# A change to a kernel

A Trainium2 kernel in Tile for eight cores. Each change is traced through the code before it is run; then its result is given, and at the end why.

## The inputs

From the reference program:

~~~python
D_MODEL = 1024
BATCH = 1
SEQ = 256
DEPTH = 1
SSM_WIDTH = D_MODEL // 2
SSM_GROUP = 16
SSM_GROUPS = SSM_WIDTH // SSM_GROUP
SSM_STATE = 64
DT_MIN = 1e-3
DT_MAX = 1e-1
ATTN_HEADS = 8
HEAD_DIM = 64
ATTN_WIDTH = ATTN_HEADS * HEAD_DIM
MOBA_BLOCK = 256
MOBA_TOPK = 3
Q_CHUNK = 16
D_FF = 4 * D_MODEL
RMS_EPS = 1e-6
NEG_INF = -1e30
IN_COLS = SSM_WIDTH + 3 * ATTN_WIDTH + 2 * D_MODEL
kernel_name = "hybrid_s5_moba_gated_block"
_drawn_inputs = setup_float32
def setup_float32(seed: int = 0) -> dict:
    key = jax.random.key(0)
    ks = jax.random.split(key, 24)
    f32 = jnp.float32
    def nrm(k, shape, scale):
        return jax.random.normal(k, shape, f32) * scale
    def gain(k):
        return 1.0 + 0.01 * jax.random.normal(k, (DEPTH, D_MODEL), f32)
    x = jax.random.normal(ks[0], (BATCH, SEQ, D_MODEL), f32)
    lam_re = -0.5 + 0.01 * jax.random.normal(ks[1], (DEPTH, SSM_GROUPS, SSM_STATE), f32)
    lam_im = (math.pi * jnp.arange(SSM_STATE, dtype=f32))[None, None, :] \
        + 0.01 * jax.random.normal(ks[2], (DEPTH, SSM_GROUPS, SSM_STATE), f32)
    log_dt = jax.random.uniform(ks[3], (DEPTH, SSM_GROUPS), f32,
                                minval=math.log(DT_MIN), maxval=math.log(DT_MAX))
    return {
        "x": x,
        "g_pre_mix": gain(ks[4]),
        "w_in": nrm(ks[5], (DEPTH, D_MODEL, IN_COLS), D_MODEL ** -0.5),
        "lam_re": lam_re,
        "lam_im": lam_im,
        "log_dt": log_dt,
        "b_re": nrm(ks[6], (DEPTH, SSM_GROUPS, SSM_STATE, SSM_GROUP), (2 * SSM_GROUP) ** -0.5),
        "b_im": nrm(ks[7], (DEPTH, SSM_GROUPS, SSM_STATE, SSM_GROUP), (2 * SSM_GROUP) ** -0.5),
        "c_re": nrm(ks[8], (DEPTH, SSM_GROUPS, SSM_GROUP, SSM_STATE), (2 * SSM_STATE) ** -0.5),
        "c_im": nrm(ks[9], (DEPTH, SSM_GROUPS, SSM_GROUP, SSM_STATE), (2 * SSM_STATE) ** -0.5),
        "d_skip": nrm(ks[10], (DEPTH, SSM_WIDTH), 1.0),
        "w_glu": nrm(ks[11], (DEPTH, SSM_WIDTH, SSM_WIDTH), SSM_WIDTH ** -0.5),
        "b_glu": nrm(ks[12], (DEPTH, SSM_WIDTH), 0.01),
        "w_branch_a": nrm(ks[13], (DEPTH, SSM_WIDTH, D_MODEL), SSM_WIDTH ** -0.5),
        "w_branch_b": nrm(ks[14], (DEPTH, ATTN_WIDTH, D_MODEL), ATTN_WIDTH ** -0.5),
        "w_out": nrm(ks[15], (DEPTH, D_MODEL, D_MODEL), D_MODEL ** -0.5),
        "g_post_mix": gain(ks[16]),
        "g_pre_ffn": gain(ks[17]),
        "w_ff1": nrm(ks[18], (DEPTH, D_MODEL, D_FF), D_MODEL ** -0.5),
        "w_ff2": nrm(ks[19], (DEPTH, D_FF, D_MODEL), D_FF ** -0.5),
        "g_post_ffn": gain(ks[20]),
    }
def setup_float32(seed=0):
    import zlib
    import numpy as np
    out = dict(_drawn_inputs(seed))
    spreads = {}
    factors = {'g_pre_mix': 5.971,
     'lam_re': 200.0,
     'b_glu': 62.422,
     'g_post_mix': 200.0,
     'g_pre_ffn': 200.0,
     'g_post_ffn': 200.0,
     'lam_im': 35.56,
     'log_dt': 40.056,
     'b_re': 50.28,
     'b_im': 50.416,
     'c_re': 50.008,
     'c_im': 49.168}
    for name, (base, spread) in spreads.items():
        noise = np.random.default_rng([zlib.crc32(name.encode()), seed]).standard_normal(out[name].shape)
        drawn = base * np.exp(spread * noise) if base else spread * noise
        out[name] = __import__('jax').numpy.asarray(drawn.astype(out[name].dtype))
    for name, factor in factors.items():
        out[name] = (out[name] * factor).astype(out[name].dtype)
    return out
def setup_inputs():
    return {k: jnp.asarray(v).astype(jnp.bfloat16) for k, v in setup_float32(0).items()}
~~~

## The kernel

This version passes the check below.

~~~python
import math
import concourse.bass as bass
from concourse import mybir
ALL = ("core_a", "core_b", "hbm")
BF = mybir.dt.bfloat16
F32 = mybir.dt.float32
F32R = mybir.dt.float32r
F16 = mybir.dt.float16
I32 = mybir.dt.int32
OP = mybir.AluOpType
ACTF = mybir.ActivationFunctionType
GROUP = [list(range(8))]
NEG = -1e30
EPS = 1e-6
MAGIC = 12582912.0
TWO_PI = 6.2831849
def input_shard_spec():
    cols = (None, None, ALL)
    return {
        "lam_re": (None, ALL, None),
        "lam_im": (None, ALL, None),
        "log_dt": (None, ALL),
        "b_re": (None, ALL, None, None),
        "b_im": (None, ALL, None, None),
        "c_re": (None, ALL, None, None),
        "c_im": (None, ALL, None, None),
        "d_skip": (None, ALL),
        "w_branch_a": cols,
        "w_branch_b": cols,
        "w_out": (None, ALL, None),
        "g_post_mix": (None, None),
        "w_ff1": cols,
        "w_ff2": (None, ALL, None),
    }
def kernel(tc, ins, outs):
    nc = tc.nc
    V, A, G, T, SP = nc.vector, nc.scalar, nc.gpsimd, nc.tensor, nc.sync
    out = outs[0][0]
    with (
        tc.sbuf_pool(name="sb", bufs=1) as sb,
        tc.psum_pool(name="ps", bufs=7) as psp,
        tc.psum_pool(name="pw", bufs=1) as pwp,
        tc.manual_schedule(),
    ):
        def bank(shape, dtype=F32, name="bank"):
            return psp.tile(shape, dtype, name=name, tag="bank")
        def t(shape, dtype=F32, name="t"):
            return sb.tile(shape, dtype, name=name, tag=name)
        def bc(ap, axis, shape):
            return ap.unsqueeze(axis).to_broadcast(shape)
        xn = t([128, 2, 1024], BF, "xn")
        xs = ins["x"][0].rearrange("(j t) d -> t j d", t=4)
        lr = t([128, 2], BF, "lr")
        li = t([128, 2], BF, "li")
        gpre_b = t([128, 8], BF, "gpre_b")
        ldt4 = t([128, 4], BF, "ldt4")
        bre = t([128, 2, 16], BF, "bre")
        bim = t([128, 2, 16], BF, "bim")
        A.preload_act_table(ACTF.Sin)
        cnat = t([64, 2, 64], BF, "cnat")
        SP.dma_start(out=xn[:, 0, :], in_=xs[0:2])
        SP.dma_start(out=xn[:, 1, :], in_=xs[2:4])
        A.dma_start(out=li[:], in_=ins["lam_im"][0].rearrange("(i g) p -> (g p) i", g=2))
        A.dma_start(out=lr[:], in_=ins["lam_re"][0].rearrange("(i g) p -> (g p) i", g=2))
        A.dma_start(out=bre[:], in_=ins["b_re"][0].rearrange("(i g) p h -> (g p) i h", g=2))
        A.dma_start(out=bim[:], in_=ins["b_im"][0].rearrange("(i g) p h -> (g p) i h", g=2))
        G.dma_start(out=ldt4[:], in_=ins["log_dt"][0:1].to_broadcast([128, 4]))
        G.dma_start(out=gpre_b[:], in_=ins["g_pre_mix"][0].rearrange("(p f) -> p f", f=8))
        pid = SP.partition_id()
        win = ins["w_in"][0].rearrange("(p f) (c n) -> p f c n", f=8, n=512)
        wqk = t([128, 8, 2, 64], BF, "wqk")
        wsv = t([128, 8, 2, 64], BF, "wsv")
        SP.dma_start(out=wsv[:], in_=win[:, :, 0:4:3, bass.ds(pid * 64, 64)])
        SP.dma_start(out=cnat[:, 0, :], in_=ins["c_re"][0].rearrange("g h p -> (g h) p"))
        SP.dma_start(out=cnat[:, 1, :], in_=ins["c_im"][0].rearrange("g h p -> (g h) p"))
        dsk_b = t([64, 1], BF, "dsk_b")
        SP.dma_start(out=dsk_b[:], in_=ins["d_skip"].rearrange("o c -> c o"))
        SP.dma_start(out=wqk[:], in_=win[:, :, 1:3, bass.ds(pid * 64, 64)])
        wing = ins["w_in"][0].rearrange("(p f) (c n) -> p f c n", f=8, n=1024)
        wg = t([128, 8, 2, 128], BF, "wg")
        SP.dma_start(out=wg[:], in_=wing[:, :, 2:4, bass.ds(pid * 128, 128)])
        wglu = t([128, 4, 512], BF, "wglu")
        SP.dma_start(out=wglu[:], in_=ins["w_glu"][0].rearrange("(p f) n -> p f n", f=4))
        bglu_b = t([128, 4], BF, "bglu_b")
        SP.dma_start(out=bglu_b[:], in_=ins["b_glu"][0].rearrange("(p f) -> p f", f=4))
        wbb = t([128, 4, 128], BF, "wbb")
        SP.dma_start(out=wbb[:], in_=ins["w_branch_b"][0].rearrange("(p f) n -> p f n", f=4))
        wba = t([128, 4, 128], BF, "wba")
        SP.dma_start(out=wba[:], in_=ins["w_branch_a"][0].rearrange("(p f) n -> p f n", f=4))
        wo = t([128, 1024], BF, "wo")
        SP.dma_start(out=wo[:], in_=ins["w_out"][0])
        xo = t([128, 256], BF, "xo")
        gmo = t([128, 256], BF, "gmo")
        gfo = t([128, 256], BF, "gfo")
        gms = ins["g_post_mix"][0].rearrange("(c f) -> c f", c=4).unsqueeze(0).to_broadcast([32, 4, 256])
        gfs = ins["g_post_ffn"][0].rearrange("(c f) -> c f", c=4).unsqueeze(0).to_broadcast([32, 4, 256])
        for a in range(2):
            SP.dma_start(
                out=xo[64 * a : 64 * a + 64, :],
                in_=ins["x"][0, bass.ds(pid * 16 + 128 * a, 16), :].rearrange("t (c f) -> (t c) f", c=4),
            )
        SP.dma_start(out=gmo[:], in_=gms)
        SP.dma_start(out=gfo[:], in_=gfs)
        gpf_b = t([128, 2, 4], BF, "gpf_b")
        for b in range(2):
            SP.dma_start(
                out=gpf_b[:, b, :], in_=ins["g_pre_ffn"][0].rearrange("(c b p) -> b p c", b=2, p=128)[b]
            )
        w1 = t([128, 4, 2, 512], BF, "w1")
        w1s = ins["w_ff1"][0].rearrange("(c b p) n -> b p c n", b=2, p=128)
        w2 = t([128, 4, 1024], BF, "w2")
        w2s = ins["w_ff2"][0].rearrange("(m p) n -> p m n", p=128)
        warm = t([128, 512], BF, "warm")
        V.memset(warm[:], 0.0)
        warm_ps = pwp.tile([128, 512], F32, name="warm_ps")
        def warmup(n, cols=256):
            for _ in range(n):
                T.matmul(warm_ps[:, 0:cols], warm[:, 0:128], warm[:, 0:cols], start=True, stop=True)
        warmup(20)
        ident = t([128, 128], BF, "ident")
        V.memset(ident[:], 1.0)
        G.affine_select(ident[:], ident[:], [[-1, 128]], OP.is_equal, 0.0, base=0, channel_multiplier=1)
        mneg = t([128, 2], F32, "mneg")
        V.memset(mneg[:], -0.5)
        ecst = t([128, 2], F32, "ecst")
        V.memset(ecst[:], math.e)
        hpi = t([128, 1], F32, "hpi")
        V.memset(hpi[:], math.pi / 2)
        pcol = t([128, 1], I32, "pcol")
        mv_i = t([128, 72], I32, "mv_i")
        krow = t([128, 256], I32, "krow")
        G.iota(pcol[:], [[0, 1]], base=0, channel_multiplier=1)
        G.iota(mv_i[:, 0:8], [[1, 8]], base=0, channel_multiplier=0)
        G.iota(mv_i[:, 8:72], [[4, 64]], base=0, channel_multiplier=0)
        G.iota(krow[:], [[1, 4], [4, 64]], base=0, channel_multiplier=0)
        ctb = t([128, 2, 192], BF, "ctb")
        G.memset(ctb[:], 0.0)
        mag = t([128, 5, 2], F32, "mag")
        V.memset(mag[:, 0, :], 1.0)
        st = t([128, 2, 2, 65], BF, "st")
        V.memset(st[:, :, :, 0:1], 0.0)
        rt = t([128, 2, 2, 64], F32, "rt")
        V.memset(rt[:, :, :, 0:1], 0.0)
        epsc = t([128, 2], F32, "epsc")
        V.memset(epsc[:, 0:1], EPS)
        pw = t([128, 2, 576], BF, "pw")
        V.memset(pw[:], 0.0)
        qw = t([128, 2, 576], BF, "qw")
        V.memset(qw[:], 0.0)
        identh = t([128, 128], F16, "identh")
        V.tensor_copy(identh[:], ident[:])
        qtok = t([128, 4], I32, "qtok")
        qtok_f = t([128, 4], F32, "qtok_f")
        V.tensor_scalar(qtok[:, 0:1], pcol[:], 63, 2, op0=OP.bitwise_and, op1=OP.logical_shift_left)
        V.tensor_scalar(qtok[:, 1:2], pcol[:], 6, None, op0=OP.logical_shift_right)
        V.tensor_scalar(qtok[:, 2:3], pcol[:], 16, None, op0=OP.bitwise_and)
        mv = t([128, 72], F32, "mv")
        V.tensor_copy(mv[:], mv_i[:])
        V.tensor_copy(qtok_f[:, 0:3], qtok[:, 0:3])
        cmask = t([128, 2], F32, "cmask")
        V.tensor_add(qtok_f[:, 0:1], qtok_f[:, 0:1], qtok_f[:, 1:2])
        V.tensor_scalar(cmask[:, 1:2], qtok_f[:, 2:3], 1.0 / 16, None, op0=OP.mult)
        V.tensor_scalar(qtok_f[:, 1:2], qtok_f[:, 0:1], 2.0, None, op0=OP.add)
        V.tensor_scalar(cmask[:, 0:1], cmask[:, 1:2], -1.0, 1.0, op0=OP.mult, op1=OP.add)
        ldt = t([128, 2], F32, "ldt")
        for g in range(2):
            V.tensor_copy(ldt[64 * g : 64 * g + 64, :], ldt4[64 * g : 64 * g + 64, g::2])
        def band(dst_name, src, width, msk):
            o_i = t([128, width], I32, dst_name + "_i")
            V.tensor_scalar(o_i[:], src, msk, None, op0=OP.bitwise_and)
            o_f = t([128, width], F32, dst_name)
            V.tensor_copy(o_f[:], o_i[:])
            return o_f
        dt = t([128, 2], F32, "dt")
        G.tensor_tensor(dt[:], ecst[:], ldt[:], OP.pow)
        limv = t([128, 2, 8], F32, "limv")
        for i in range(2):
            V.tensor_scalar(limv[:, i, :], mv[:, 0:8], li[:, i : i + 1], 1 / (2 * math.pi), op0=OP.mult, op1=OP.mult)
        d2 = t([128, 2], F32, "d2")
        V.tensor_mul(d2[:], li[:], li[:])
        mask = t([128, 2, 256], BF, "mask")
        for a in range(2):
            V.tensor_scalar(mask[:, a, :], krow[:], qtok_f[:, a : a + 1], NEG, op0=OP.is_gt, op1=OP.mult)
        ss = t([128, 2], F32, "ss")
        ms = t([128, 2], F32, "ms")
        rstd = t([128, 2], F32, "rstd")
        junk = t([128, 1024], BF, "junk")
        junk2 = t([128, 1024], BF, "junk2")
        A.activation(junk[:], xn[:, 0, :], ACTF.Square, accum_out=ss[:, 0:1])
        A.activation(junk2[:], xn[:, 1, :], ACTF.Square, accum_out=ss[:, 1:2])
        xs_ = t([128, 2, 1024], F16, "xs_")
        def mean(a):
            V.tensor_scalar(ms[:, a : a + 1], ss[:, a : a + 1], 1.0 / 1024, EPS, op0=OP.mult, op1=OP.add)
            G.tensor_tensor(rstd[:, a : a + 1], ms[:, a : a + 1], mneg[:, 0:1], OP.pow)
        def normed(a):
            V.tensor_scalar(xs_[:, a, :], xn[:, a, :], rstd[:, a : a + 1], None, op0=OP.mult)
        gpre = t([128, 8], F32, "gpre")
        args = t([128, 2, 8], F32, "args")
        V.tensor_mul(args[:], limv[:], bc(dt[:], 2, [128, 2, 8]))
        mean(0)
        ld = t([128, 2], F32, "ld")
        V.tensor_mul(ld[:], lr[:], dt[:])
        thd = t([128, 2], F32, "thd")
        V.scalar_tensor_tensor(thd[:], li[:], 1 / (2 * math.pi), dt[:], OP.mult, OP.mult)
        rns = t([128, 2, 8], F32, "rns")
        V.tensor_scalar(rns[:], args[:], MAGIC, MAGIC, op0=OP.add, op1=OP.subtract)
        den = t([128, 2], F32, "den")
        V.tensor_mul(den[:], lr[:], lr[:])
        V.tensor_sub(args[:], args[:], rns[:])
        V.tensor_add(den[:], den[:], d2[:])
        aabs = t([128, 2, 8], F32, "aabs")
        V.scalar_tensor_tensor(aabs[:], args[:], -1.0, args[:], OP.mult, OP.max)
        V.tensor_copy(gpre[:], gpre_b[:])
        rden = t([128, 2], F32, "rden")
        V.reciprocal(rden[:], den[:])
        G.tensor_tensor(mag[:, 1, :], ecst[:], ld[:], OP.pow)
        normed(0)
        mean(1)
        lrd = t([128, 2], F32, "lrd")
        lid = t([128, 2], F32, "lid")
        V.tensor_mul(lrd[:], lr[:], rden[:])
        V.tensor_mul(lid[:], li[:], rden[:])
        S3 = [128, 2, 16]
        bl = t([128, 2, 2, 16], F32, "bl")
        tm = t([128, 2, 2, 16], F32, "tm")
        V.tensor_mul(mag[:, 2, :], mag[:, 1, :], mag[:, 1, :])
        V.tensor_mul(bl[:, 0], bre[:], bc(lrd[:], 2, S3))
        V.tensor_mul(mag[:, 3:5, :], mag[:, 1:3, :], bc(mag[:, 2, :], 1, [128, 2, 2]))
        V.tensor_mul(tm[:, 0], bim[:], bc(lid[:], 2, S3))
        G.tensor_mul(bl[:, 1], bim[:], bc(lrd[:], 2, S3))
        G.tensor_mul(tm[:, 1], bre[:], bc(lid[:], 2, S3))
        G.tensor_sub(bl[:, 1], bl[:, 1], tm[:, 1])
        normed(1)
        V.tensor_add(bl[:, 0], bl[:, 0], tm[:, 0])
        xpa = bank([128, 4, 256], F16, "xpa")
        xpb = bank([128, 4, 256], F16, "xpb")
        xp = [xpa[:, k] for k in range(4)] + [xpb[:, k] for k in range(4)]
        for a in range(2):
            for k in (0, 4, 1, 5, 2, 6, 3, 7):
                T.transpose(xp[k][:, 128 * a : 128 * a + 128], xs_[:, a, k::8], identh[:])
            warmup(4, 128)
        trs = t([128, 2, 2, 8], F32, "trs")
        A.activation(trs[:, 0], args[:], ACTF.Sin, scale=TWO_PI)
        A.activation(trs[:, 1], aabs[:], ACTF.Sin, bias=hpi[:, 0:1], scale=-TWO_PI)
        xh = t([128, 8, 256], F16, "xh")
        def x_out(k, eng):
            if eng is A:
                A.activation(xh[:, k, :], xp[k], ACTF.Copy, scale=gpre[:, k : k + 1])
            else:
                V.tensor_scalar(xh[:, k, :], xp[k], gpre[:, k : k + 1], None, op0=OP.mult)
        arg0 = t([128, 2, 64], F32, "arg0")
        for i in range(2):
            A.activation(arg0[:, i, :], mv[:, 8:72], ACTF.Copy, scale=thd[:, i : i + 1])
        cexp = t([64, 2, 2, 64], BF, "cexp")
        for g in range(2):
            A.activation(cexp[:, :, g, :], cnat[:], ACTF.Copy, scale=cmask[0:64, g : g + 1])
        ct_ps = bank([128, 2, 64], BF, "ct_ps")
        for c in range(2):
            T.transpose(ct_ps[:, c, :], cexp[:, c].rearrange("p g q -> p (g q)"), ident[0:64, 0:64])
        ct = t([128, 2, 2, 32], F32, "ct")
        x_out(0, A)
        x_out(1, A)
        A.copy(ct[:, 0].rearrange("p i h -> p (i h)"), ct_ps[:, 0])
        A.mul(ct[:, 1].rearrange("p i h -> p (i h)"), ct_ps[:, 1], -1.0)
        x_out(2, A)
        x_out(3, A)
        ar = t([128, 2, 5], F32, "ar")
        ai = t([128, 2, 5], F32, "ai")
        wr = t([128, 2, 4], F32, "wr")
        wi = t([128, 2, 4], F32, "wi")
        magv = mag[:].rearrange("p m i -> p i m")
        V.tensor_mul(ar[:], magv, trs[:, 1, :, 0:5])
        V.tensor_mul(ai[:], magv, trs[:, 0, :, 0:5])
        V.tensor_sub(wr[:], ar[:, :, 1:5], ar[:, :, 0:4])
        V.tensor_sub(wi[:], ai[:, :, 1:5], ai[:, :, 0:4])
        S16 = [128, 2, 4, 16]
        tq = [t(S16, F32, f"tq{j}") for j in range(4)]
        b_r, b_i = bc(bl[:, 0], 2, S16), bc(bl[:, 1], 2, S16)
        w_r, w_i = bc(wr[:], 3, S16), bc(wi[:], 3, S16)
        def blk(tile_, c, lo, hi, off, width):
            v = tile_[lo:hi, c, :].rearrange("p (i s) -> p i s", i=2)[:, :, 0:256]
            return v.rearrange("p i (m x) -> p i m x", m=4)[:, :, :, off : off + width]
        def p_prod(c, eng):
            eng.tensor_tensor(tq[2 * c][:], w_r, (b_r, b_i)[c], OP.mult)
            eng.tensor_tensor(tq[2 * c + 1][:], w_i, (b_i, b_r)[c], OP.mult)
        def p_sum(c, eng):
            for g in range(2):
                lo, hi = 64 * g, 64 * g + 64
                eng.tensor_tensor(
                    blk(pw, c, lo, hi, 16 * g, 16),
                    tq[2 * c][lo:hi],
                    tq[2 * c + 1][lo:hi],
                    OP.subtract if c == 0 else OP.add,
                )
        arg = t([128, 2, 64], F32, "arg")
        rn2 = t([128, 2, 64], F32, "rn2")
        G.tensor_scalar(rn2[:], arg0[:], MAGIC, MAGIC, op0=OP.add, op1=OP.subtract)
        p_prod(1, G)
        G.tensor_sub(arg[:], arg0[:], rn2[:])
        p_prod(0, V)
        p_sum(0, V)
        x_out(4, V)
        x_out(5, V)
        p_sum(1, V)
        x_out(6, V)
        x_out(7, V)
        sv_ps = bank([64, 256], F32, "sv_ps")
        pT = t([64, 2, 2, 4, 128], BF, "pT")
        pt_ps = [bank([64, 2, 4, 128], BF, f"pt_ps{c}") for c in range(2)]
        qk_ps = bank([128, 256], F32, "qk_ps")
        def p_transpose(c):
            for i in range(2):
                for m in range(4):
                    b0 = 256 * i + 64 * m
                    T.transpose(pt_ps[c][:, i, m, :], pw[:, c, b0 : b0 + 64], ident[:])
        def sv_mm(ks):
            for k in ks:
                T.matmul(sv_ps[:], wsv[:, k, 0, :], xh[:, k, :], start=(k == 0), stop=(k == 7))
        sv_mm((0, 1))
        p_transpose(0)
        sv_mm((4, 2, 5))
        p_transpose(1)
        sv_mm((3, 6, 7))
        aabs2 = t([128, 2, 64], F32, "aabs2")
        cosb = t([128, 2, 64], F32, "cosb")
        sinb = t([128, 2, 64], F32, "sinb")
        A.copy(pT[:, 0], pt_ps[0][:])
        ub = t([64, 256], BF, "ub")
        A.copy(ub[:], sv_ps[:])
        A.activation(aabs2[:], arg[:], ACTF.Abs)
        A.activation(cosb[:], aabs2[:], ACTF.Sin, bias=hpi[:, 0:1], scale=-TWO_PI)
        A.activation(sinb[:], arg[:], ACTF.Sin, scale=TWO_PI)
        V.tensor_copy(pT[:, 1], pt_ps[1][:])
        for c in range(2):
            V.tensor_copy(ctb[:, c].rearrange("p (i s) -> p i s", i=2)[:, :, 0:32], ct[:, c])
        vvkw = bank([128, 512], F32, "vvkw")
        vv = vvkw[:, 0:256].rearrange("p (i c j) -> p i c j", i=2, c=2)
        kw_ps = vvkw[0:64, 256:512].rearrange("p (d n) -> p d n", d=4)
        for c in range(2):
            for i in range(2):
                for tau in range(4):
                    T.matmul(
                        vv[:, i, c, :],
                        pT[:, c, i, 3 - tau, :],
                        ub[:, 64 * tau : 64 * tau + 64],
                        start=(tau == 0),
                        stop=(tau == 3),
                    )
        for k in range(8):
            T.matmul(
                qk_ps[:], wqk[:, k].rearrange("p q c -> p (q c)"), xh[:, k, :], start=(k == 0), stop=(k == 7)
            )
        for c in range(2):
            G.tensor_copy(rt[:, :, c, 1:64], bc(mag[:, 4, :], 2, [128, 2, 63]))
        nai = t([128, 2, 4], F32, "nai")
        G.tensor_scalar(nai[:], ai[:, :, 1:5], -1.0, None, op0=OP.mult)
        dsk = t([64, 1], F32, "dsk")
        dskd = t([64, 64], BF, "dskd")
        G.tensor_copy(dsk[:], dsk_b[:])
        G.tensor_scalar(dskd[:], ident[0:64, 0:64], dsk[:, 0:1], None, op0=OP.mult)
        S4 = [128, 2, 4, 32]
        c_r, c_n = bc(ct[:, 0], 2, S4), bc(ct[:, 1], 2, S4)
        a_r1, a_i1, a_n1 = bc(ar[:, :, 1:5], 3, S4), bc(ai[:, :, 1:5], 3, S4), bc(nai[:], 3, S4)
        tz = [t(S4, F32, f"tz{j}") for j in range(4)]
        G.tensor_mul(tz[0][:], a_r1, c_r)
        G.tensor_mul(tz[1][:], a_i1, c_n)
        G.tensor_add(blk(qw, 0, 0, 128, 0, 32), tz[0][:], tz[1][:])
        G.tensor_mul(tz[2][:], a_r1, c_n)
        G.tensor_mul(tz[3][:], a_n1, c_r)
        G.tensor_add(blk(qw, 1, 0, 128, 0, 32), tz[2][:], tz[3][:])
        prow = t([128, 128], I32, "prow")
        G.iota(prow[:], [[1, 128]], base=0, channel_multiplier=0)
        t1 = t([128, 2, 2, 64], F32, "t1")
        t2 = t([128, 2, 2, 64], F32, "t2")
        V.tensor_mul(t1[:], vv, bc(cosb[:], 2, [128, 2, 2, 64]))
        V.tensor_mul(t2[:, :, 0, :], vv[:, :, 1, :], sinb[:])
        V.scalar_tensor_tensor(t2[:, :, 1, :], vv[:, :, 0, :], -1.0, sinb[:], OP.mult, OP.mult)
        V.tensor_add(t1[:], t1[:], t2[:])
        ws_ = t([128, 2, 2, 64], F32, "ws_")
        flat = lambda x: x[:].rearrange("p i c j -> p (i c j)")
        V.tensor_tensor_scan(flat(ws_), flat(rt), flat(t1), 0.0, OP.mult, OP.add)
        u1 = t([128, 2, 2, 64], F32, "u1")
        u2 = t([128, 2, 2, 64], F32, "u2")
        V.tensor_mul(u1[:], ws_[:], bc(cosb[:], 2, [128, 2, 2, 64]))
        V.tensor_mul(u2[:, :, 0, :], ws_[:, :, 1, :], sinb[:])
        V.scalar_tensor_tensor(u2[:, :, 1, :], ws_[:, :, 0, :], -1.0, sinb[:], OP.mult, OP.mult)
        V.tensor_sub(st[:, :, :, 1:65], u1[:], u2[:])
        for d in range(4):
            for j, (i, c) in enumerate(((0, 0), (0, 1), (1, 0), (1, 1))):
                T.matmul(
                    kw_ps[:, d, :],
                    pw[:, c, 256 * i + 64 * d : 256 * i + 64 * d + 64],
                    ctb[:, c, 64 * i : 64 * i + 64],
                    start=(j == 0),
                    stop=(j == 3 and d > 0),
                )
            if d == 0:
                T.matmul(kw_ps[:, 0, :], ident[0:64, 0:64], dskd[:], start=False, stop=True)
        qf = t([64, 256], F32R, "qf")
        kf = t([64, 256], F32R, "kf")
        vn = t([128, 2, 64], BF, "vn")
        kw = t([64, 4, 64], BF, "kw")
        gt = []
        A.copy(qf[:], qk_ps[0:64, :])
        A.copy(kf[:], qk_ps[64:128, :])
        A.copy(kw[:], kw_ps)
        A.preload_act_table(ACTF.Gelu_apprx_tanh)
        s_ps = []
        for a in range(2):
            s_ps.append(bank([128, 256], F32, f"s_ps{a}"))
            T.matmul(s_ps[a][:], ident[:], mask[:, a], start=True, stop=False)
            T.matmul(s_ps[a][:], qf[:, 128 * a : 128 * a + 128], kf[:], start=False, stop=True)
        def gate(q):
            g_ps = bank([128, 256], F32, "g_ps")
            for k in range(8):
                T.matmul(g_ps[:], wg[:, k, q, :], xh[:, k, :], start=(k == 0), stop=(k == 7))
            gh = t([128, 256], F32, f"gh{q}")
            A.activation(gh[:], g_ps[:], ACTF.Tanh, scale=0.5)
            gt.append(gh)
        y_ps = bank([64, 256], F32, "y_ps")
        for d in range(4):
            T.matmul(
                y_ps[:, 64 * d : 256],
                kw[:, d, :],
                ub[:, 0 : 256 - 64 * d],
                start=(d == 0),
                stop=True,
                skip_group_check=(d > 0),
            )
        v_ps = bank([128, 2, 64], F32, "v_ps")
        for a in range(2):
            for k in range(8):
                T.matmul(
                    v_ps[:, a, :], xh[:, k, 128 * a : 128 * a + 128], wsv[:, k, 1, :], start=(k == 0), stop=(k == 7)
                )
        A.copy(vn[:], v_ps[:])
        for tt in range(4):
            for i in range(2):
                for c in range(2):
                    T.matmul(
                        y_ps[:, 64 * tt : 64 * tt + 64],
                        qw[:, c, 256 * i + 64 * tt : 256 * i + 64 * tt + 64],
                        st[:, i, c, 0:64],
                        start=False,
                        stop=True,
                        skip_group_check=True,
                    )
        vall = t([128, 4, 256], BF, "vall")
        yball = t([128, 4, 256], BF, "yball")
        with tc.collective(replica_groups=GROUP, shared_outs=[vall[:], yball[:]], sems=2) as cc:
            rv, ry = cc.sems
            vs = t([64, 256], BF, "vs")
            A.activation(vs[:], y_ps[:], ACTF.Gelu_apprx_tanh)
            A.preload_act_table(ACTF.Exp)
            gate(0)
            gate(1)
            pT_ps = bank([128, 2, 256], BF, "pT_ps")
            pn = []
            for a in range(2):
                mx = t([128, 1], F32, f"mx{a}")
                V.reduce_max(mx[:], s_ps[a][:], axis=mybir.AxisListType.X)
                nb = t([128, 1], F32, f"nb{a}")
                V.tensor_scalar(nb[:], mx[:], -0.125, None, op0=OP.mult)
                pe = t([128, 256], F32, f"pe{a}")
                sm = t([128, 1], F32, f"sm{a}")
                A.activation(pe[:], s_ps[a][:], ACTF.Exp, bias=nb[:, 0:1], scale=0.125, accum_out=sm[:, 0:1])
                pn.append((pe, sm))
            n = cc.remote_dma_broadcast_einops(
                vall[:], vs[:], remote_sem=rv, repeat="R (q f) t -> S (R q) f t", sizes=dict(q=16, f=4)
            )
            G.memset(w1[0:1, 0, :, 0:1], 0.0)
            SP.dma_start(out=w1[:, :, 0, :], in_=w1s[0])
            SP.dma_start(out=w1[:, :, 1, :], in_=w1s[1])
            cc.wait_inc(rv, n, acquire=[vall[:]])
            ya = t([128, 4, 256], BF, "ya")
            def glu(fo):
                gl = bank([128, 256], F32, "gl")
                for f in range(4):
                    T.matmul(gl[:], wglu[:, f, fo::4], vall[:, f, :], start=(f == 0), stop=(f == 3))
                tg = t([128, 256], BF, f"tg{fo}")
                A.activation(tg[:], gl[:], ACTF.Tanh, bias=bgluh[:, fo : fo + 1], scale=0.5)
                return tg
            def glu_mul(fo, tg):
                V.scalar_tensor_tensor(ya[:, fo, :], tg[:], 1.0, vall[:, fo, :], OP.add, OP.mult)
            bgluh = t([128, 4], F32, "bgluh")
            V.tensor_scalar(bgluh[:], bglu_b[:], 0.5, None, op0=OP.mult)
            tgs = [glu(0), glu(1)]
            for a in range(2):
                pe, sm = pn[a]
                rs = t([128, 1], F32, f"rs{a}")
                V.reciprocal(rs[:], sm[:])
                pn_ = t([128, 256], BF, f"pn{a}")
                V.tensor_scalar(pn_[:], pe[:], rs[:, 0:1], None, op0=OP.mult)
                for kk in range(2):
                    T.transpose(pT_ps[:, kk, 128 * a : 128 * a + 128], pn_[:, 128 * kk : 128 * kk + 128], ident[:])
                tgs.append(glu(2 + a))
            pTs = t([128, 2, 256], BF, "pTs")
            V.tensor_copy(pTs[:], pT_ps[:])
            glu_mul(0, tgs[0])
            yb_ps = bank([64, 256], F32, "yb_ps")
            for kk in range(2):
                T.matmul(yb_ps[:], vn[:, kk, :], pTs[:, kk, :], start=(kk == 0), stop=(kk == 1))
            ybs = t([64, 256], BF, "ybs")
            A.mul(ybs[:], yb_ps[:], 2.0)
            for fo in range(1, 4):
                glu_mul(fo, tgs[fo])
            A.preload_act_table_set("natural_log_exp_and_others")
            a_ps = bank([128, 256], F32, "a_ps")
            for f in range(4):
                T.matmul(a_ps[:], wba[:, f, :], ya[:, f, :], start=(f == 0), stop=(f == 3))
            def gated(gate, src, name):
                m_ = t([128, 256], BF, name)
                V.scalar_tensor_tensor(
                    m_[:].rearrange("p (j t) -> p t j", t=4),
                    gate[:].rearrange("p (t j) -> p t j", t=4),
                    1.0,
                    src[:].rearrange("p (t j) -> p t j", t=4),
                    OP.add,
                    OP.mult,
                )
                return m_
            mga = gated(gt[0], a_ps, "mga")
            n = cc.remote_dma_broadcast_einops(
                yball[:], ybs[:], remote_sem=ry, repeat="R (q f) t -> S (R q) f t", sizes=dict(q=16, f=4)
            )
            mxb = [[bank([128, 512], F32, f"mx_{a}{h}") for h in range(2)] for a in range(2)]
            def mix(src, last):
                for a in range(2):
                    for h in range(2):
                        T.matmul(
                            mxb[a][h][:],
                            src[:, 128 * a : 128 * a + 128],
                            wo[:, 512 * h : 512 * h + 512],
                            start=not last,
                            stop=last,
                        )
            mix(mga, False)
            p124 = band("p124", pcol[:], 1, 124)
            r124 = band("r124", prow[:], 128, 124)
            bsum = t([128, 128], F32, "bsum")
            V.tensor_scalar(bsum[:], r124[:], p124[:, 0:1], None, op0=OP.is_equal)
            G.memset(w2[0:1, 0, 0:1], 0.0)
            SP.dma_start(out=w2[:, 0:2, :], in_=w2s[:, 0:2, :])
            cc.wait_inc(ry, n, acquire=[yball[:]])
        def products(name, lhs, rhs_list):
            banks = [[bank([128, 512], F32, f"{name}_{a}{h}") for h in range(2)] for a in range(2)]
            n_m = len(rhs_list)
            for a in range(2):
                for m in range(n_m):
                    for h in range(2):
                        T.matmul(
                            banks[a][h][:],
                            lhs(m)[:, 128 * a : 128 * a + 128],
                            rhs_list[m][:, 512 * h : 512 * h + 512],
                            start=(m == 0),
                            stop=(m == n_m - 1),
                        )
            return banks
        def scatter(cc, sem, part, banks, rcv, scale, after=None):
            n = 0
            for a in range(2):
                V.tensor_scalar(part[:, a, 0:512], banks[a][0][:], scale, None, op0=OP.mult)
                A.mul(part[:, a, 512:1024], banks[a][1][:], scale)
            for a in range(2):
                n += cc.remote_dma_broadcast_einops(
                    rcv[64 * a : 64 * a + 64],
                    part[:, a, :],
                    remote_sem=sem,
                    rearrange="R (S t) (q f) -> S (t q) R f",
                    sizes=dict(q=4, t=16),
                )
            if after is not None:
                after()
            cc.wait_inc(sem, n, acquire=[rcv[:]])
        def summed(rcv):
            s = bank([128, 256], F32, "sum_ps")
            for k in range(8):
                T.matmul(s[:], ident[:], rcv[:, k, :], start=(k == 0), stop=(k == 7))
            return s
        def mean_square(src, name, **kw_):
            jk = t([128, 256], BF, "jk_" + name)
            so = t([128, 1], F32, "so_" + name)
            A.activation(jk[:], src, ACTF.Square, accum_out=so[:, 0:1], **kw_)
            p = bank([128, 1], F32, "ms_ps")
            T.matmul(p[:], bsum[:], so[:], start=True, stop=True)
            return p
        def rsqrt(p, name):
            l = t([128, 1], F32, "l_" + name)
            A.activation(l[:], p[:], ACTF.Ln, bias=epsc[:, 0:1], scale=1.0 / 1024)
            r = t([128, 1], F32, "r_" + name)
            A.activation(r[:], l[:], ACTF.Exp, scale=-0.5)
            return r
        mrcv = t([128, 8, 256], BF, "mrcv")
        with tc.collective(replica_groups=GROUP, shared_outs=[mrcv[:]], sems=1) as cc:
            b_ps = bank([128, 256], F32, "b_ps")
            for f in range(4):
                T.matmul(b_ps[:], wbb[:, f, :], yball[:, f, :], start=(f == 0), stop=(f == 3))
            mgb = gated(gt[1], b_ps, "mgb")
            warmup(2, 256)
            mix(mgb, True)
            mpart = t([128, 2, 1024], BF, "mpart")
            def last_load():
                G.memset(w2[0:1, 2, 0:1], 0.0)
                SP.dma_start(out=w2[:, 2:4, :], in_=w2s[:, 2:4, :])
            scatter(cc, cc.sems[0], mpart, mxb, mrcv, 0.25, after=last_load)
            warmup(9)
        hall = t([128, 2, 8, 128], BF, "hall")
        with tc.collective(replica_groups=GROUP, shared_outs=[hall[:]], sems=2) as cc:
            M_ps = summed(mrcv)
            m_sq = mean_square(M_ps[:], "m")
            Mg = t([128, 256], F32, "Mg")
            V.tensor_mul(Mg[:], M_ps[:], gmo[:])
            rm = rsqrt(m_sq, "m")
            gpf = t([128, 2, 4], F32, "gpf")
            V.tensor_copy(gpf[:], gpf_b[:])
            warmup(3)
            hb = t([128, 256], BF, "hb")
            V.scalar_tensor_tensor(hb[:], Mg[:], rm[:, 0:1], xo[:], OP.mult, OP.add)
            hT = t([128, 2, 128], BF, "hT")
            for b in range(2):
                h_ps = bank([128, 128], BF, "h_ps")
                T.transpose(h_ps[:], hb[:, 128 * b : 128 * b + 128], ident[:])
                V.tensor_tensor(
                    hT[:, b, :].rearrange("p (t c) -> p t c", c=4),
                    h_ps[:].rearrange("p (t c) -> p t c", c=4),
                    gpf[:, b, :].unsqueeze(1).to_broadcast([128, 32, 4]),
                    OP.mult,
                )
            n = [
                cc.remote_dma_broadcast_einops(hall[:, b], hT[:, b, :], remote_sem=cc.sems[b], repeat="R p n -> S p R n")
                for b in range(2)
            ]
            ho = t([128, 256], F32, "ho")
            V.scalar_tensor_tensor(ho[:], Mg[:], rm[:, 0:1], xo[:], OP.mult, OP.add)
            for b in range(2):
                cc.wait_inc(cc.sems[b], n[b], acquire=[hall[:, b]])
            warmup(5)
        frcv = t([128, 8, 256], BF, "frcv")
        with tc.collective(replica_groups=GROUP, shared_outs=[frcv[:]], sems=1) as cc:
            hs_ps = mean_square(ho[:], "h")
            v2 = t([128, 1], F32, "v2")
            V.tensor_scalar(v2[:], hs_ps[:], 1.0 / 1024, EPS, op0=OP.mult, op1=OP.add)
            r2 = t([128, 1], F32, "r2")
            V.reciprocal(r2[:], v2[:])
            hid = t([128, 4, 256], BF, "hid")
            f_ps = [bank([128, 256], F32, f"f_ps{m}") for m in range(4)]
            def ff1(b, m):
                for c in range(4):
                    rhs = hall[:, b].rearrange("p r (t c) -> p c r t", c=4)[:, c]
                    T.matmul(
                        f_ps[m][:],
                        w1[:, c, b, 128 * m : 128 * m + 128],
                        rhs,
                        start=(b == 0 and c == 0),
                        stop=(b == 1 and c == 3),
                    )
            for m in range(4):
                ff1(0, m)
            for m in range(4):
                ff1(1, m)
                rl_ = t([128, 256], BF, f"rl_{m}")
                A.activation(
                    rl_[:].rearrange("p (a r t) -> p r a t", a=2, r=8),
                    f_ps[m][:].rearrange("p (r a t) -> p r a t", r=8, a=2),
                    ACTF.Relu,
                )
                V.tensor_mul(hid[:, m, :], rl_[:], rl_[:])
            fpart = t([128, 2, 1024], BF, "fpart")
            banks = products("fx", lambda m: hid[:, m], [w2[:, m] for m in range(4)])
            scatter(cc, cc.sems[0], fpart, banks, frcv, 1.0)
            warmup(9)
        oall = t([128, 8, 256], BF, "oall")
        orow = out.rearrange("(a r t) d -> a t r d", a=2, r=8)
        with tc.collective(replica_groups=GROUP, shared_outs=[oall[:]], sems=2) as cc:
            F_ps = summed(frcv)
            f_sq = mean_square(F_ps[:], "f", scale=r2[:, 0:1])
            Fg = t([128, 256], F32, "Fg")
            V.tensor_mul(Fg[:], F_ps[:], gfo[:])
            rf = rsqrt(f_sq, "f")
            rf2 = t([128, 1], F32, "rf2")
            V.tensor_mul(rf2[:], rf[:], r2[:])
            ob = t([128, 256], BF, "ob")
            V.scalar_tensor_tensor(ob[:], Fg[:], rf2[:, 0:1], ho[:], OP.mult, OP.add)
            n = [
                cc.remote_dma_broadcast_einops(
                    oall[64 * a : 64 * a + 64], ob[64 * a : 64 * a + 64], remote_sem=cc.sems[a], repeat="R p f -> S p R f"
                )
                for a in range(2)
            ]
            for a in range(2):
                cc.wait_inc(cc.sems[a], n[a], acquire=[oall[64 * a : 64 * a + 64]])
        for a in range(2):
            eng = SP if a == 0 else A
            eng.dma_start(
                out=orow[a].rearrange("t r (c f) -> (t c) r f", c=4), in_=oall[64 * a : 64 * a + 64]
            )
~~~

## The check

Each version is built for the chip and then run in the instruction-level simulator with its race detector on. The run must end, and the outputs must be finite and agree with the reference within bounds. A version can fail by a data race, a semaphore race, a deadlock, NaN or inf, wrong values, a read of memory that it has not written, or a refusal by the build. The simulator fills memory that was never written with NaN and refuses most reads of bytes that still belong to an earlier tile. Tile gives a tile its slot at its first write; tiles of one tag take their slots in the order in which the code first writes them, while other ready work may be reordered; a deadlock over slots is found when the kernel is built.

## Change 1, to the kernel above

~~~diff
--- before.py
+++ after.py
@@ -304,18 +304,18 @@
         p_sum(1, V)
         x_out(6, V)
         x_out(7, V)
-        sv_ps = bank([64, 256], F32, "sv_ps")
-        pT = t([64, 2, 2, 4, 128], BF, "pT")
-        pt_ps = [bank([64, 2, 4, 128], BF, f"pt_ps{c}") for c in range(2)]
+        sv_ps = bank([128, 256], F32, "sv_ps")
+        pT = t([128, 2, 2, 2, 128], BF, "pT")
+        pt_ps = [bank([128, 2, 2, 128], BF, f"pt_ps{c}") for c in range(2)]
         qk_ps = bank([128, 256], F32, "qk_ps")
         def p_transpose(c):
             for i in range(2):
-                for m in range(4):
-                    b0 = 256 * i + 64 * m
-                    T.transpose(pt_ps[c][:, i, m, :], pw[:, c, b0 : b0 + 64], ident[:])
+                for m in range(2):
+                    b0 = 256 * i + 128 * m
+                    T.transpose(pt_ps[c][:, i, m, :], pw[:, c, b0 : b0 + 128], ident[:])
         def sv_mm(ks):
             for k in ks:
-                T.matmul(sv_ps[:], wsv[:, k, 0, :], xh[:, k, :], start=(k == 0), stop=(k == 7))
+                T.matmul(sv_ps[:], wsv[:, k, 0:1, :].to_broadcast([128, 2, 64]), xh[:, k, :], start=(k == 0), stop=(k == 7))
         sv_mm((0, 1))
         p_transpose(0)
         sv_mm((4, 2, 5))
@@ -325,12 +325,14 @@
         cosb = t([128, 2, 64], F32, "cosb")
         sinb = t([128, 2, 64], F32, "sinb")
         A.copy(pT[:, 0], pt_ps[0][:])
-        ub = t([64, 256], BF, "ub")
-        A.copy(ub[:], sv_ps[:])
+        ub2 = t([128, 256], BF, "ub2")
+        ub = ub2[0:64, :]
         A.activation(aabs2[:], arg[:], ACTF.Abs)
+        A.copy(ub, sv_ps[0:64, :])
         A.activation(cosb[:], aabs2[:], ACTF.Sin, bias=hpi[:, 0:1], scale=-TWO_PI)
         A.activation(sinb[:], arg[:], ACTF.Sin, scale=TWO_PI)
         V.tensor_copy(pT[:, 1], pt_ps[1][:])
+        V.tensor_copy(ub2[64:128, 64:256], sv_ps[64:128, 0:192])
         for c in range(2):
             V.tensor_copy(ctb[:, c].rearrange("p (i s) -> p i s", i=2)[:, :, 0:32], ct[:, c])
         vvkw = bank([128, 512], F32, "vvkw")
@@ -338,13 +340,13 @@
         kw_ps = vvkw[0:64, 256:512].rearrange("p (d n) -> p d n", d=4)
         for c in range(2):
             for i in range(2):
-                for tau in range(4):
+                for m in range(2):
                     T.matmul(
                         vv[:, i, c, :],
-                        pT[:, c, i, 3 - tau, :],
-                        ub[:, 64 * tau : 64 * tau + 64],
-                        start=(tau == 0),
-                        stop=(tau == 3),
+                        pT[:, c, i, m, :],
+                        ub2[:, 192 - 128 * m : 256 - 128 * m],
+                        start=(m == 0),
+                        stop=(m == 1),
                     )
         for k in range(8):
             T.matmul(
@@ -368,8 +370,8 @@
         G.tensor_mul(tz[2][:], a_r1, c_n)
         G.tensor_mul(tz[3][:], a_n1, c_r)
         G.tensor_add(blk(qw, 1, 0, 128, 0, 32), tz[2][:], tz[3][:])
-        prow = t([128, 128], I32, "prow")
-        G.iota(prow[:], [[1, 128]], base=0, channel_multiplier=0)
+        prow = t([128, 256], I32, "prow")
+        G.iota(prow[:], [[1, 256]], base=0, channel_multiplier=0)
         t1 = t([128, 2, 2, 64], F32, "t1")
         t2 = t([128, 2, 2, 64], F32, "t2")
         V.tensor_mul(t1[:], vv, bc(cosb[:], 2, [128, 2, 2, 64]))
@@ -410,12 +412,13 @@
             s_ps.append(bank([128, 256], F32, f"s_ps{a}"))
             T.matmul(s_ps[a][:], ident[:], mask[:, a], start=True, stop=False)
             T.matmul(s_ps[a][:], qf[:, 128 * a : 128 * a + 128], kf[:], start=False, stop=True)
-        def gate(q):
-            g_ps = bank([128, 256], F32, "g_ps")
-            for k in range(8):
-                T.matmul(g_ps[:], wg[:, k, q, :], xh[:, k, :], start=(k == 0), stop=(k == 7))
+        g_ps = [bank([128, 256], F32, f"g_ps{q}") for q in range(2)]
+        def gate_mm(q, ks):
+            for k in ks:
+                T.matmul(g_ps[q][:], wg[:, k, q, :], xh[:, k, :], start=(k == 0), stop=(k == 7))
+        def gate_act(q):
             gh = t([128, 256], F32, f"gh{q}")
-            A.activation(gh[:], g_ps[:], ACTF.Tanh, scale=0.5)
+            A.activation(gh[:], g_ps[q][:], ACTF.Tanh, scale=0.5)
             gt.append(gh)
         y_ps = bank([64, 256], F32, "y_ps")
         for d in range(4):
@@ -427,13 +430,6 @@
                 stop=True,
                 skip_group_check=(d > 0),
             )
-        v_ps = bank([128, 2, 64], F32, "v_ps")
-        for a in range(2):
-            for k in range(8):
-                T.matmul(
-                    v_ps[:, a, :], xh[:, k, 128 * a : 128 * a + 128], wsv[:, k, 1, :], start=(k == 0), stop=(k == 7)
-                )
-        A.copy(vn[:], v_ps[:])
         for tt in range(4):
             for i in range(2):
                 for c in range(2):
@@ -452,8 +448,14 @@
             vs = t([64, 256], BF, "vs")
             A.activation(vs[:], y_ps[:], ACTF.Gelu_apprx_tanh)
             A.preload_act_table(ACTF.Exp)
-            gate(0)
-            gate(1)
+            v_ps = bank([128, 2, 64], F32, "v_ps")
+            for a in range(2):
+                for k in range(8):
+                    T.matmul(
+                        v_ps[:, a, :], xh[:, k, 128 * a : 128 * a + 128], wsv[:, k, 1, :], start=(k == 0), stop=(k == 7)
+                    )
+            gate_mm(0, range(8))
+            gate_mm(1, range(3))
             pT_ps = bank([128, 2, 256], BF, "pT_ps")
             pn = []
             for a in range(2):
@@ -465,6 +467,16 @@
                 sm = t([128, 1], F32, f"sm{a}")
                 A.activation(pe[:], s_ps[a][:], ACTF.Exp, bias=nb[:, 0:1], scale=0.125, accum_out=sm[:, 0:1])
                 pn.append((pe, sm))
+            bgluh = t([128, 4], F32, "bgluh")
+            V.tensor_scalar(bgluh[:], bglu_b[:], 0.5, None, op0=OP.mult)
+            p124 = band("p124", pcol[:], 1, 124)
+            r124 = band("r124", prow[:, 0:128], 128, 124)
+            p15 = band("p15", pcol[:], 1, 15)
+            bsum = t([128, 128], F32, "bsum")
+            V.tensor_scalar(bsum[:], r124[:], p124[:, 0:1], None, op0=OP.is_equal)
+            V.tensor_scalar(p15[:], p15[:], 4.0, 127.0, op0=OP.mult, op1=OP.add)
+            spread = t([128, 256], BF, "spread")
+            V.tensor_scalar(spread[:], prow[:], p15[:, 0:1], None, op0=OP.is_equal)
             n = cc.remote_dma_broadcast_einops(
                 vall[:], vs[:], remote_sem=rv, repeat="R (q f) t -> S (R q) f t", sizes=dict(q=16, f=4)
             )
@@ -482,8 +494,7 @@
                 return tg
             def glu_mul(fo, tg):
                 V.scalar_tensor_tensor(ya[:, fo, :], tg[:], 1.0, vall[:, fo, :], OP.add, OP.mult)
-            bgluh = t([128, 4], F32, "bgluh")
-            V.tensor_scalar(bgluh[:], bglu_b[:], 0.5, None, op0=OP.mult)
+            V.tensor_copy(vn[:], v_ps[:])
             tgs = [glu(0), glu(1)]
             for a in range(2):
                 pe, sm = pn[a]
@@ -502,6 +513,9 @@
                 T.matmul(yb_ps[:], vn[:, kk, :], pTs[:, kk, :], start=(kk == 0), stop=(kk == 1))
             ybs = t([64, 256], BF, "ybs")
             A.mul(ybs[:], yb_ps[:], 2.0)
+            gate_mm(1, range(3, 8))
+            gate_act(0)
+            gate_act(1)
             for fo in range(1, 4):
                 glu_mul(fo, tgs[fo])
             A.preload_act_table_set("natural_log_exp_and_others")
@@ -535,10 +549,6 @@
                             stop=last,
                         )
             mix(mga, False)
-            p124 = band("p124", pcol[:], 1, 124)
-            r124 = band("r124", prow[:], 128, 124)
-            bsum = t([128, 128], F32, "bsum")
-            V.tensor_scalar(bsum[:], r124[:], p124[:, 0:1], None, op0=OP.is_equal)
             G.memset(w2[0:1, 0, 0:1], 0.0)
             SP.dma_start(out=w2[:, 0:2, :], in_=w2s[:, 0:2, :])
             cc.wait_inc(ry, n, acquire=[yball[:]])
@@ -556,26 +566,33 @@
                             stop=(m == n_m - 1),
                         )
             return banks
-        def scatter(cc, sem, part, banks, rcv, scale, after=None):
-            n = 0
+        def scatter(cc, part, banks, rcv, scale, after=None):
+            n = []
             for a in range(2):
                 V.tensor_scalar(part[:, a, 0:512], banks[a][0][:], scale, None, op0=OP.mult)
                 A.mul(part[:, a, 512:1024], banks[a][1][:], scale)
             for a in range(2):
-                n += cc.remote_dma_broadcast_einops(
-                    rcv[64 * a : 64 * a + 64],
-                    part[:, a, :],
-                    remote_sem=sem,
-                    rearrange="R (S t) (q f) -> S (t q) R f",
-                    sizes=dict(q=4, t=16),
+                n.append(
+                    cc.remote_dma_broadcast_einops(
+                        rcv[:, a, :], part[:, a, :], remote_sem=cc.sems[a], rearrange="R (S t) f -> S (R t) f", sizes=dict(t=16)
+                    )
                 )
             if after is not None:
                 after()
-            cc.wait_inc(sem, n, acquire=[rcv[:]])
+            for a in range(2):
+                cc.wait_inc(cc.sems[a], n[a], acquire=[rcv[:, a, :]])
         def summed(rcv):
             s = bank([128, 256], F32, "sum_ps")
-            for k in range(8):
-                T.matmul(s[:], ident[:], rcv[:, k, :], start=(k == 0), stop=(k == 7))
+            for a in range(2):
+                for q in range(4):
+                    off = 127 - 64 * a - q
+                    T.matmul(
+                        s[:],
+                        spread[:, off : off + 128],
+                        rcv[:, a, 256 * q : 256 * q + 256],
+                        start=(a == 0 and q == 0),
+                        stop=(a == 1 and q == 3),
+                    )
             return s
         def mean_square(src, name, **kw_):
             jk = t([128, 256], BF, "jk_" + name)
@@ -590,8 +607,8 @@
             r = t([128, 1], F32, "r_" + name)
             A.activation(r[:], l[:], ACTF.Exp, scale=-0.5)
             return r
-        mrcv = t([128, 8, 256], BF, "mrcv")
-        with tc.collective(replica_groups=GROUP, shared_outs=[mrcv[:]], sems=1) as cc:
+        mrcv = t([128, 2, 1024], BF, "mrcv")
+        with tc.collective(replica_groups=GROUP, shared_outs=[mrcv[:]], sems=2) as cc:
             b_ps = bank([128, 256], F32, "b_ps")
             for f in range(4):
                 T.matmul(b_ps[:], wbb[:, f, :], yball[:, f, :], start=(f == 0), stop=(f == 3))
@@ -602,18 +619,19 @@
             def last_load():
                 G.memset(w2[0:1, 2, 0:1], 0.0)
                 SP.dma_start(out=w2[:, 2:4, :], in_=w2s[:, 2:4, :])
-            scatter(cc, cc.sems[0], mpart, mxb, mrcv, 0.25, after=last_load)
+            scatter(cc, mpart, mxb, mrcv, 0.25, after=last_load)
             warmup(9)
         hall = t([128, 2, 8, 128], BF, "hall")
         with tc.collective(replica_groups=GROUP, shared_outs=[hall[:]], sems=2) as cc:
             M_ps = summed(mrcv)
+            warmup(5, 128)
             m_sq = mean_square(M_ps[:], "m")
             Mg = t([128, 256], F32, "Mg")
             V.tensor_mul(Mg[:], M_ps[:], gmo[:])
             rm = rsqrt(m_sq, "m")
             gpf = t([128, 2, 4], F32, "gpf")
             V.tensor_copy(gpf[:], gpf_b[:])
-            warmup(3)
+            warmup(10, 128)
             hb = t([128, 256], BF, "hb")
             V.scalar_tensor_tensor(hb[:], Mg[:], rm[:, 0:1], xo[:], OP.mult, OP.add)
             hT = t([128, 2, 128], BF, "hT")
@@ -634,9 +652,9 @@
             V.scalar_tensor_tensor(ho[:], Mg[:], rm[:, 0:1], xo[:], OP.mult, OP.add)
             for b in range(2):
                 cc.wait_inc(cc.sems[b], n[b], acquire=[hall[:, b]])
-            warmup(5)
-        frcv = t([128, 8, 256], BF, "frcv")
-        with tc.collective(replica_groups=GROUP, shared_outs=[frcv[:]], sems=1) as cc:
+            warmup(15, 128)
+        frcv = t([128, 2, 1024], BF, "frcv")
+        with tc.collective(replica_groups=GROUP, shared_outs=[frcv[:]], sems=2) as cc:
             hs_ps = mean_square(ho[:], "h")
             v2 = t([128, 1], F32, "v2")
             V.tensor_scalar(v2[:], hs_ps[:], 1.0 / 1024, EPS, op0=OP.mult, op1=OP.add)
@@ -667,7 +685,7 @@
                 V.tensor_mul(hid[:, m, :], rl_[:], rl_[:])
             fpart = t([128, 2, 1024], BF, "fpart")
             banks = products("fx", lambda m: hid[:, m], [w2[:, m] for m in range(4)])
-            scatter(cc, cc.sems[0], fpart, banks, frcv, 1.0)
+            scatter(cc, fpart, banks, frcv, 1.0)
             warmup(9)
         oall = t([128, 8, 256], BF, "oall")
         orow = out.rearrange("(a r t) d -> a t r d", a=2, r=8)
~~~

### Trace

1. The hunks in order.
- `sv_ps` grows to [128, 256]; `pT` and `pt_ps` become 128 partitions by two blocks; the transposes take 128 columns of `pw`; the `sv_mm` stationary operand becomes a broadcast [128, 2, 64].
- `ub` becomes a view of the new `ub2`; two copies fill it on ScalarE and VectorE.
- The `vv` loop takes two K=128 matmuls instead of four K=64.
- `prow` doubles to 256 columns.
- `gate` splits into `gate_mm` and `gate_act`; `g_ps` is a pair of tag "bank".
- The `v_ps` block moves into the first collective; its copy to `vn` moves to VectorE after the first wait.
- `bgluh`, `p124`, `r124`, `bsum` move earlier; `p15` and `spread` are new.
- `scatter` uses two semaphores and a new row layout; `summed` uses `spread`; `mrcv` and `frcv` become [128, 2, 1024] with `sems=2`.
- Warmup counts change.

2. Is `wsv[:, k, 0:1, :].to_broadcast([128, 2, 64])` a legal stationary operand? It keeps partitions in dim 0 and has free sizes 2 and 64, 128 columns in all, within the 128-column array. Output row r holds channel r mod 64, so `sv_ps` rows 64 to 127 duplicate rows 0 to 63. A moving operand of three dims against a flat output is used in `ff1` through `rhs`; for a stationary one the Trainium skill does not give a rule on a zero step beyond the element-step form of operands. A builder refusal here is a small residual doubt. Output is 256 fp32 = 1024 bytes, in one bank.

3. Do the wide transposes gather the right blocks? `blk` puts i=0 data at 64m+16g and i=1 data at 288+64m+16g, which is 256+64m+32+16g. The slice `256 * i + 128 * m` to +128 therefore holds sub-blocks 2m and 2m+1 whole: i=0,m=0 covers 0:128; i=1,m=1 covers 384:512, and the last i=1 data ends at 288+192+32=512. Transposed, rows 0:64 are block 2m and rows 64:128 are block 2m+1. `pt_ps[c]` is 2·2·128·2 = 1024 bytes. Shapes match the two copies into `pT`.

4. Does `ub2` line up? Rows 0:64 are u; `ub2[64:128, 64:256] = sv_ps[64:128, 0:192]` gives u shifted by 64 columns. Formerly block b paired with tau=3-b. For m=0, columns 192:256: the lower rows give tau 3 for block 0, the upper rows give u 128:192, tau 2, for block 1. For m=1, columns 64:128: lower tau 1 with block 2, upper u 0:64, tau 0, with block 3. All correct.

Is unwritten memory read? `ub2[64:128, 0:64]` is never written. The lowest column that the K=128 matmuls read is 64, and all other uses go through `ub = ub2[0:64, :]`. Closed.

5. Can the two copies out of `sv_ps` collide? ScalarE reads partitions 0:64 and VectorE 64:128. The PSUM page of the Trainium skill puts collisions at bank × 32-partition quadrant, and these use quadrants 0,1 and 2,3. Both follow the last `sv_mm` by a tile dependency. They write disjoint partitions of `ub2`, and partitions do not change across either copy.

6. Slots of tag "bank", 7 in all, in order of first write: xpa, xpb, ct_ps, sv_ps, pt_ps0, pt_ps1, vvkw, qk_ps, s_ps0, s_ps1, y_ps, v_ps, g0, g1, then gl, gl, pT_ps, gl, gl, yb_ps, a_ps and the four mxb. The `tile()` calls for `g_ps` before `y_ps` do not count. At v_ps, `vs` has already read y_ps. At g1 the live set is s0, s1, v_ps, g0, g1: five. The Exp activations then end s0 and s1. At the first gl: v_ps is ended by `V.tensor_copy(vn[:], v_ps[:])`, which stands before `tgs = [glu(0), glu(1)]`; live are g0, g1, gl.

At yb_ps: g0 and g1 are still open, since `gate_act(0)` comes after `A.mul(ybs[:], yb_ps[:], 2.0)`. Would a fixed rotation by seven bite? yb_ps stands seven after g0, so a strict rotation would make yb_ps wait on `gate_act(0)`, which sits behind the ybs copy on ScalarE. Tile, however, takes slots from a free pool: s0, s1, y, v_ps and the early gl slots are free by then, and at most five are held with pT_ps and a gl. No cycle.

At the mxb tiles, a_ps has been read by `mga` and both gates have ended. Four mxb plus b_ps make five. Later products are as before.

7. Does the split accumulation of g1 survive? `gate_mm(1, range(3))` starts with k=0, and `gate_mm(1, range(3, 8))` continues with start false. The matmuls in between write other tiles, hence other banks, so no `first_mm` clears its bits. `v_ps` has two groups in one bank, but the first is complete before the second starts, and clearing bits leaves data.

`gt` is appended twice before `gated(gt[0], ...)`. The Tanh runs before `A.preload_act_table_set("natural_log_exp_and_others")`, under the exp set, which the ScalarE page says holds tanh.

8. Queue order around the first collective. PE: v_ps, g0, part of g1, gl0, gl1, the transposes of a=0, gl2, the transposes of a=1, gl3, yb, the rest of g1, a_ps. VectorE: maxima, masks, vn copy, reciprocals, pTs, glu_mul(0). ScalarE: Gelu, Exp, glu tanhs, ybs, gates. Each read follows its producer in program order, so no cross-queue cycle appears. `vn` is written before the yb matmul reads it.

9. `spread`: `p15` becomes 4·(p&15)+127, an fp32 pointer scalar, compared against int32 `prow`; `mask` uses the same operand kinds from `krow`. `prow` is written by the iota before this. `r124` takes `prow[:, 0:128]`, so `bsum` keeps its contents. `bgluh` is written before `glu` reads it.

10. `summed`: with off = 127-64a-q, output row m takes partition p where off+m = 127+4(p&15), so m = 64a+q+4(p&15). For a=0,q=0: off 127, slice 127:255, rows 0,4,...,60. For a=0,q=2: off 125, rows 2,...,62. For a=1,q=3: off 60, rows 67,...,127. All slices lie inside 256.

The transfer `"R (S t) f -> S (R t) f"` with t=16 puts source R, token t at partition 16R+t, so p&15 = t and the eight partitions of one t are summed. The earlier layout was row 64a + 4t + q with feature 256q+f, identical. `rcv` is filled in all 128 partitions and both a, so the zero weights never meet NaN fill.

11. Semaphores: each `a` has its own `cc.sems[a]`, its own n, and an acquire of `rcv[:, a, :]`, covering the whole buffer; both collectives declare `sems=2`, and both calls drop the `sem` argument. One semaphore per transfer is the arrangement `hall` uses; no increment can meet the other wait.

12. Warmups write only `warm_ps` in its own pool, and nothing reads it. SBUF: pT shrinks by 2048 bytes while prow and spread add about 1 KiB. No growth.

13. No fault was followed to a failure. The riskiest new access is the K=128 read of `ub2`, closed by the column bound `192 - 128 * m` ≥ 64; next is the late release of g0, closed by the free pool of slots. The remaining doubt is the broadcast stationary operand. A pass is expected.

Verdict before the run: it passes the check (chance of passing: 84 in 100).

### Result

The version was refused by the build.

~~~text
AssertionError: matmul: the stationary operand (lhsT) lowers to [[1024, 128], [0, 2], [1, 64]], which must be a [K, M] pattern with exactly one free dimension (got 3 dims including the partition dim); slice or rearrange lhsT so its free dims merge (the compiler back end: "RHS AP can only have one free dimension")
~~~

## Trying a fix

The build refuses the stationary operand of the `sv_ps` matmul. Its pattern is [[1024, 128], [0, 2], [1, 64]]: 1024 is the row of `wsv` (8·2·64), 128 the partitions, [0, 2] the zero-step repeat from `to_broadcast([128, 2, 64])`, and [1, 64] the channels. A zero step beside a unit step cannot merge into one free dimension, and lhsT may have only one. Step 2 counted 128 columns and left the form as a doubt. Change 1 replaced `wsv[:, k, 0, :]` with this broadcast. A repair can supply 128 columns that really lie side by side, so that `sv_ps` still gets both copies of u for the K=128 matmuls. A duplicated SBUF tile does that with one accumulation group; two groups on partition halves would double the matmuls. The other printed lhsT operands, `spread`, `pT` and `wqk` among them, have one free dimension.

~~~diff
--- before.py
+++ after.py
@@ -233,4 +233,6 @@
         normed(1)
         V.tensor_add(bl[:, 0], bl[:, 0], tm[:, 0])
+        wuu = t([128, 8, 2, 64], BF, "wuu")
+        V.tensor_copy(wuu[:], bc(wsv[:, :, 0, :], 2, [128, 8, 2, 64]))
         xpa = bank([128, 4, 256], F16, "xpa")
         xpb = bank([128, 4, 256], F16, "xpb")
@@ -316,5 +318,5 @@
         def sv_mm(ks):
             for k in ks:
-                T.matmul(sv_ps[:], wsv[:, k, 0:1, :].to_broadcast([128, 2, 64]), xh[:, k, :], start=(k == 0), stop=(k == 7))
+                T.matmul(sv_ps[:], wuu[:, k].rearrange("p q c -> p (q c)"), xh[:, k, :], start=(k == 0), stop=(k == 7))
         sv_mm((0, 1))
         p_transpose(0)
~~~

`wuu[:, k]` is 2 by 64 contiguous elements, and the rearrange already used for `wqk` merges them into [1, 128]. The broadcast now stands only on the input of a VectorE copy, where `bc` is used elsewhere. The copy waits for the `wsv` load, which depends on nothing from VectorE, so no cycle arises. It costs 2 KiB per partition, about what `pT` gave up. The rest of change 1 was never built, so a fault in the new scatter or `spread` may still show. Chance of passing: 84 in 100.

The patched version passed the check.

The run confirms that a merged stationary operand removes the refusal, and that the rest of change 1 passes the check; the patched version was not run on a chip. It cures the fault and keeps the duplicated rows of `sv_ps`. The 128 columns need one constant step, though, and need not lie side by side: `wglu[:, f, fo::4]` is a stationary operand at step 4. The patch takes 2 KiB more per partition, and VectorE's later work now stands behind a copy that waits for the `wsv` load. Pool, after `G.tensor_sub(bl[:, 1], bl[:, 1], tm[:, 1])`, is another place for that copy, untested.

## Why change 1 failed

Two free dims merge into one only if the outer step equals the inner count times the inner step, and a repeat by a zero step never meets that over a longer run. The rule that lhsT has exactly one free dimension comes from the build's message. Before the change, the slice `wsv[:, k, 0, :]` fixed both outer indices and left one contiguous run of channels, so nothing had to merge.

On a chip. The build refuses this version, so no program exists and nothing reaches a chip.

The trace in hindsight. Step 2 reached the right operand and let it go: "A builder refusal here is a small residual doubt." It compared with `rhs` in `ff1`, a moving operand, which shows nothing about lhsT. Nor is that `rhs` a case of two unmergeable free dims: in `hall` its `r` step is 128, and its `t` dim has 32 elements at step 4, so 32·4 = 128 and the two merge. The step never wrote the stationary pattern as step and count pairs, which would have shown the zero step beside the run of channels.

The printed kernel gave a hint: stationary slices such as `wg[:, k, q, :]` leave one free dim, and `wqk[:, k].rearrange("p q c -> p (q c)")` merges two explicitly. The patched version takes that second form on a tile that really holds both copies. Step 13 named this doubt as the one left and still forecast a pass. The run of the patched version showed no second fault behind it.

To carry over. When a change puts a broadcast or multi-dim slice into a matmul's stationary operand, write it as [step, count] pairs and check that the free dims merge into one; a step of 0 over a longer run does not.
